# A change to a kernel

A Trainium2 kernel in raw Bass. Each change is traced through the code before it is run; then its result is given, and at the end why.

## The inputs

From the reference program:

~~~python
D_MODEL = 1024
BATCH = 1
SEQ = 512
DEPTH = 2
GRID_W = 64
CTX_LEN = 256
EPS = 1e-6
F_MIN = 1e-6
A_HEAD_DIM = 128
A_HEADS = D_MODEL // (2 * A_HEAD_DIM)
A_WIDTH = A_HEADS * A_HEAD_DIM
HGRN_CHUNK = 64
B_GROUPS = 4
B_WIDTH = D_MODEL - A_WIDTH
B_GROUP_DIM = B_WIDTH // B_GROUPS
B_CHUNK = 128
EV_IN = 5 * A_WIDTH + 2 * B_WIDTH
C_WIDTH = D_MODEL // 4
C_GROUPS = 4
C_GROUP_DIM = C_WIDTH // C_GROUPS
MLA_V_DIM = 128
MLA_HEADS = (D_MODEL - C_WIDTH) // MLA_V_DIM
MLA_NOPE = 128
MLA_ROPE = 64
MLA_QK = MLA_NOPE + MLA_ROPE
Q_LORA = 384
KV_LORA = 256
OD_IN = C_WIDTH + Q_LORA + KV_LORA + MLA_ROPE
ROPE_THETA = 10000.0
ATTN_BLOCK = 128
D_FF = 2816
CONV_W = 3
HEAD_DIM = 64
MIX_WIDTH = D_MODEL
A_HEADS_2 = MIX_WIDTH // 2 // HEAD_DIM
A_PATTERNS = ((128, 1), (512, 4), (2048, 16))
B_HEADS = MIX_WIDTH // 2 // (2 * HEAD_DIM)
C_HEADS = MIX_WIDTH // HEAD_DIM
C_KV_HEADS = C_HEADS // 4
C_HALF_WINDOW = 128
Q_BLOCK = 128
A_WIDTH_2 = A_HEADS_2 * HEAD_DIM
def setup_inputs(seed=0):
    out = dict(first_inputs(seed))
    for name, value in second_inputs(seed + 1).items():
        if name != "x":
            out[name + "_2"] = value
    return out
def setup_inputs(seed=0):
    import zlib
    import numpy as np
    out = dict(_drawn_inputs(seed))
    spreads = {}
    factors = {'ctx': 6.542,
     'norm_mix_w': 7.765,
     'norm_ffn_w': 6.514,
     'ev_onorm_w': 8.0,
     'ev_vnorm_w': 8.0,
     'ev_bs': 3.59,
     'od_qa_norm_w': 8.0,
     'od_w_qb': 2.852,
     'od_kva_norm_w': 8.0,
     'od_q_norm_w': 8.0,
     'od_k_norm_w': 8.0,
     'ffn_conv_b': 8.0,
     'ada_b_2': 4.487,
     'norm_g_2': 5.438,
     'diff_lq1_2': 8.0,
     'diff_lk1_2': 8.0,
     'diff_lq2_2': 8.0,
     'diff_lk2_2': 8.0,
     'diff_subln_g_2': 8.0,
     'c_sink_2': 5.434}
    for name, (base, spread) in spreads.items():
        noise = np.random.default_rng([zlib.crc32(name.encode()), seed]).standard_normal(out[name].shape)
        drawn = base * np.exp(spread * noise) if base else spread * noise
        out[name] = jnp.asarray(drawn.astype(out[name].dtype))
    for name, factor in factors.items():
        out[name] = (out[name] * factor).astype(out[name].dtype)
    return out
~~~

## The kernel

This version passes the check below. Parts that the changes do not touch are left out, as marked.

~~~python
from contextlib import ExitStack
import itertools
import numpy as np
import concourse.bass as bass
from concourse import mybir
F32 = mybir.dt.float32
F32R = mybir.dt.float32r
U32 = mybir.dt.uint32
ALU = mybir.AluOpType
ACT = mybir.ActivationFunctionType
AX = mybir.AxisListType
P = 128
D = 1024
KT = D // P
S = 512
CTX = 256
T = S + CTX
# ... lines 18 to 22 left out
HEADS_M = 6
# ... lines 24 to 43 left out
    at, out = 0, {}
# ... lines 45 to 52 left out
FIRST_MODS = 6
ADA_SLOTS = 4
ADA_BANK = 7
ROUND_MODS = (6, 5)
LATER = dict(up0=(0, 20), up1=(20, 8))
LATER_PER, LATER_FIRST = 4, 16
SPLIT = dict(
# ... lines 60 to 63 left out
for _name, (_k, _) in SPLIT.items():
    SPLIT_BEFORE[_name] = _n
    _n += _k
B8 = tuple(range(8))
B5 = tuple(range(5))
V_RUNS = dict(
    win0=((6, 2, 4, 256, 12, 6),), win1=((6, 2, 4, 256, 12, 6),), wmlp=((2, 2, 4, 256, 4, 6), (4, 2, 4, 256, 7, 6)),
    winE=((8, 4, 2, 512, 8, 4), (20, 4, 2, 512, 20, 4)), winC=((10, 2, 4, 256, 10, 4),),
# ... lines 72 to 77 left out
SUMS = dict(
# ... lines 79 to 81 left out
    n1=(4, B8), up0=(88, B8), down0=(12, B8),
    n2=(4, (5, 6)), n2d=(2, (7, 4)), winM=(11, B5), nlat=(7, (5, 6, 7)), qb=(9, B8), ropek=(1, (7,)), kvb=(21, B5), nqkM=(2, (5,)), nqk=(21, (6, 7)),
    fa=(4, (0, 1, 2, 3)), ropeq=(3, (0, 1, 2)), fb=(4, (3, 2, 4, 5)),
    mS=(24, (0, 2)), mT=(24, (4,)), mV=(6, (6,)), mL=(6, (7,)), woutM=(8, B8),
# ... lines 86 to 92 stand in the diff
    total, out = [0] * n_rings, {}
    for name, row in table.items():
        n, places = row[0], row[ring]
        out[name] = {b: total[b] for b in places}
# ... lines 97 to 100 left out
def bank_use(stage, k, loops=0):
# ... lines 102 to 119 left out
U_HALF = S // 2 + 2
U_SIZE = KT * 2 * U_HALF
PAIRS = dict(a=4, b=4, c=8)
PAIRS_BEFORE = dict(a=0, b=4, c=8)
UNITS_BEFORE = dict(a=0, b=16, c=32)
BANDED_ORDER = [8 * a + r + 4 * x for a in range(2) for r in range(4) for x in range(2)]
class Step:
# ... lines 127 to 132 left out
    def link(self, ins):
        self.eng.wait_ge(self.sem, self.mark(ins))
# ... lines 135 to 144 left out
def two_blocks(nc, dram, out):
    with ExitStack() as ctx:
# ... lines 147 to 162 left out
        small = sb("small", 96)
# ... lines 164 to 170 left out
        ARENA = 27292
        RING, HB = NSLOT * SLOT, KT * T
        def parts(name, at, *shape):
            with nc.sbuf_tensor(f"{name}_before", [P, at], F32), nc.sbuf_tensor(name, [P, *shape], F32R) as place:
                assert at + int(np.prod(shape)) <= RING + HB + ARENA
            return place[:]
# ... lines 177 to 187 stand in the diff
        YQ = parts("y_last", ARENA_AT + WK_AT + 7 * S, 2, KT // 2, T)
        YH, YLo = (parts(f"y{x}", ARENA_AT + x * KT * S, KT, S) for x in (0, 1))
        IN_W0 = parts("in_parts_w0", ARENA_AT + WK_AT, 7, S)
# ... lines 191 to 213 left out
        arena = sb("arena", ARENA)
        HL = Hbuf[:, 0:KT * S].rearrange("p (k n) -> p k n", k=KT)
# ... lines 216 to 222 left out
        def V(name, k=None):
            a, b = VECS_AT[name]
            return vecs[:, a:b] if k is None else vecs[:, a + k:a + k + 1]
        def carve(*shapes, at=0):
            views = []
            for shape in shapes:
                n = int(np.prod(shape))
                v = arena[:, at:at + n]
                if len(shape) > 1:
                    names = [f"d{i}" for i in range(len(shape))]
                    v = v.rearrange(f"p ({' '.join(names)}) -> p {' '.join(names)}",
                                    **dict(zip(names[1:], shape[1:])))
                views.append(v)
                at += n
            assert at <= ARENA, at
            return views
# ... lines 239 to 246 left out
        ident = C("ident")
# ... lines 248 to 277 left out
        y_hi, y_lo = sem("y_hi"), sem("y_lo")
        lat_scaled, lat_hi, lat_lo = sem("lat_scaled"), sem("lat_hi"), sem("lat_lo")
        g_hi, g_lo = sem("g_hi"), sem("g_lo")
        def bank_ap(stage, k):
            return ps[:, bank_use(stage, k)[0], :]
        def open_bank(eng, stage, k, loops=0):
            b, used = bank_use(stage, k, loops)
            if not (isinstance(used, int) and used == 0):
                eng.wait_ge(bank_free[b], used)
            return ps[:, b, :]
        def sums_done(ins, stage, k):
            ins.then_inc(bank_full[bank_use(stage, k)[0]], 1)
        def await_sums(eng, stage, k, loops=0):
            b, used = bank_use(stage, k, loops)
            eng.wait_ge(bank_full[b], used + 1)
            return ps[:, b, :]
        def taken(ins, stage, k):
            ins.then_inc(bank_free[bank_use(stage, k)[0]], 1)
        def await_taken(eng, stage, k, loops=0):
            b, used = bank_use(stage, k, loops)
            eng.wait_ge(bank_free[b], used + 1)
        def await_all_taken(eng, stage, n=None):
            n = SUMS[stage][0] if n is None else n
            for k in range(max(0, n - len(SUMS[stage][1])), n):
                await_taken(eng, stage, k)
        def split_use(stage, k, pairs=0):
            n = SPLIT_BEFORE[stage] + k
            return n % 2, pairs + n // 2
        def load_split(eng, stage, k, row, pairs=0):
# ... lines 307 to 331 left out
        def await_spent(eng, stage, k, pairs=None):
# ... lines 333 to 349 left out
        def split_hi(stage, k, pairs=0, spent=None):
# ... lines 351 to 358 left out
        def split_lo(stage, k, pairs=0):
# ... lines 360 to 366 left out
        def await_parts(eng, stage, k, pairs=0):
# ... lines 368 to 448 left out
        def mean(pe, stage, k, some=None):
# ... lines 450 to 510 left out
        def scale_tile(stage, k, j, tick=None):
# ... lines 512 to 535 left out
        def shift_high(stage, k, between=None):
# ... lines 537 to 656 left out
        def split_features(pe, stage, c, sums, g, kt, width, src, segs, ready=None, loops=0, pairs=0):
# ... lines 658 to 754 left out
        at = CONST_AT["masks"][0]
# ... lines 756 to 789 left out
        STEPS = hgrn_steps()
# ... lines 791 to 867 left out
        NM, LSUM, LINV, SKX = carve((2, 4, 2), (2, 4, 2), (2, 4, 2), (2, 4, 2), at=ARENA - 4 * P)
# ... lines 869 to 886 left out
        y_even = sem("y_even")
        m_max = sem("m_max")
# ... lines 889 to 896 stand in the diff
        e_bias = [sem("e_bias0"), sem("e_bias1")]
        e_p, e_mix = sem("e_p"), sem("e_mix")
        e_val = sem("e_val")
        e_inv = sem("e_inv")
        e_sink = sem("e_sink")
        SINKS = small[:, 24:40]
        lam_sem = sem("lam_sem")
        e_hi, e_low = sem("e_hi"), sem("e_low")
        LOW_CONST = in_fours(const[:, CONST_AT["masks"][0]:CONST_AT["masks"][0] + 4 * S])
        SCORE_ORDER_E = dict(winE=(2, 3, 0, 1, 4, 5, 6, 7, *range(12, 20)), winC=(2, 3, 0, 1, *range(4, 10)))
        def score_part(stage, g):
            if stage == "winE":
                x, k = divmod(g if g < 8 else g - 4, 4)
                return E_PARTS[x][:, k, :], (SQR, E_LOW_CONST, E_LOW_H, E_LOW_X)[x][:, k, :], 1.0 if x % 2 else 0.125
            if g >= 8:
                return C_PARTS[1][:, g - 8, :], E_LOW_X[:, g - 8, :], 1.0
            return C_PARTS[0][:, g, :], (E_LOW_CONST, E_LOW_H)[g // 4][:, g % 4, :], 0.125
# ... lines 914 to 917 left out
        def score_high(stage, g):
            high, _, scale = score_part(stage, g)
            if g < 2:
                await_taken(nc.scalar, stage, g)
                nc.scalar.activation(high, first_whole(stage, g), ACT.Copy).then_inc(e_hi, 1)
            else:
                bank = await_sums(nc.scalar, stage, g)
                nc.scalar.activation(high, bank[:, :], ACT.Copy, scale=scale).then_inc(e_hi, 1)
        def score_low(stage, g):
            high, low_, scale = score_part(stage, g)
            nc.vector.wait_ge(e_hi, score_no(stage, g) + 1)
            if g < 2:
                nc.vector.tensor_tensor(low_, first_whole(stage, g), high.bitcast(F32), ALU.subtract).then_inc(e_low, 1)
# ... lines 931 to 934 left out
        def key_tiles(kind, i):
            return range(4) if kind != "c" else range(max(0, i - 1), min(4, i + 2))
        def earlier(kind, u, lag):
            if u >= lag:
                return kind, u - lag
            return ("a", 4 * PAIRS["a"] + u - lag) if kind == "b" else None
        def turned_sum(kind, u, x):
            return u if kind == "b" else 2 * u + x
        def await_values(eng, kind, u):
            p, i = divmod(u, 4)
            if i == 3:
# ... lines 946 to 951 stand in the diff
            return E_T[:, u % 2, x, 0:len(key_tiles(kind, u % 4)), :]
        def column(tile, kind, u, x):
            p, i = divmod(u, 4)
            return tile[:, (PAIRS_BEFORE[kind] + p) % 2, i, x:x + 1]
        ITEMS = dict(
            n0=modulated(0, 0, (0, 1), "n0"), ro0=readout_items(0), ro1=readout_items(1), n1=modulated(0, 1, (0, 1), "n1"),
            n2=modulated(1, 0, (0, 1), "n2"), nlat=lat_items(), nqk=qk_items(), n3=modulated(1, 1, (0,), "n3"),
            n4=modulated2(0, "n4"), nB=subln_items(), n5=modulated2(1, "n5"), n6=final_items(),
# ... lines 960 to 988 left out
        def _(sp):
            sp.dma_start(vecs[:, :], dram["vecs"]).then_inc(const_in, 16)
# ... lines 991 to 1035 left out
            def late_pair(stage, q):
                first, _ = LATER[stage]
                m = LATER_PER * first + 2 * q
                for x in range(2):
                    if not (isinstance(q, int) and m == 0):
                        sp.wait_ge(late_used, m + (x - 1))
                    sp.dma_start(LATE_W[x], dram["late_w"][m + x]).then_inc(late_full[x], 16)
            def load_up(stage):
                n, pairs, lag = SPLIT[stage][0], 2 * LATER[stage][1], 3 if stage == "up0" else 7
                for k in range(lag + 1):
                    load_split(sp, stage, k, k)
                    if k == 3 and stage == "up0":
                        for s in range(2):
                            await_sums(sp, *mean_sum("n1", s))
# ... lines 1050 to 1077 left out
            def tables(kind, pairs):
                for p in pairs:
                    pp = PAIRS_BEFORE[kind] + p
                    if pp >= 2:
# ... lines 1082 to 1088 stand in the diff
                    continue
                if stage in LATER:
                    load_up(stage)
# ... lines 1092 to 1099 left out
                        sp.dma_start(M_TS[h][other, :].bitcast(F32), M_TLOW[h // 2][mine, :].bitcast(F32)).then_inc(rot_in[h], 16)
                if stage == "winE":
                    with sp.Fori(0, 4) as i:
# ... lines 1103 to 1109 stand in the diff
                        load_split(sp, stage, k, i * 2 + k, i)
                if n % 2:
                    load_split(sp, stage, n - 1, n - 1)
                if stage == "winM":
                    await_all_taken(sp, "down0")
                    await_sums(sp, "winM", 1)
                    for name, to in (("cos", M_COS), ("sin", M_SIN)):
                        sp.dma_start(to, dram[name]).then_inc(m_tab, 16)
                    for name, to in (("cc", M_CC), ("dft", M_DFT)):
                        sp.dma_start(to, dram[name]).then_inc(m_dft, 16)
# ... lines 1120 to 1126 stand in the diff
                    for k in range(2):
                        load_split(sp, "woutC", k, k)
                    tables("c", range(2, 8))
            for k in range(0, KT, 2):
                sp.wait_ge(y_out, k + 2)
                sp.dma_start(out[:, k:k + 2, :], HL[:, k:k + 2, :]).then_inc(out_done, 16)
            sp.wait_ge(out_done, 16 * (KT // 2))
        @block.tensor
        def _(pe):
            def mod_sums(g):
                if g:
                    pe.wait_ge(ada_row, g)
                for half in range(2):
# ... lines 1140 to 1152 left out
                    ins.then_inc(ada_sums if half else ada_half, 1)
# ... lines 1154 to 1194 left out
                def scores(n):
                    w = n % 2
                    def full(x, ka, qa):
                        bank = open_bank(pe, SS, score_sum(n, x)).rearrange("p (h c t) -> p h c t", h=2, c=2)
                        for h in range(2):
                            for c in range(2):
                                ins = nc.tensor.matmul(bank[:, h, c, :], WK[:, w, ka, h, c, :], WK[:, w, qa, h, c, :],
                                                       start=True, stop=True)
                        sums_done(ins, SS, score_sum(n, x))
                    pe.wait_ge(hg_ops, 3 * (6 * r + n) + 1)
                    full(LEAVES, LK, LQ)
                    pe.wait_ge(hg_ops, 3 * (6 * r + n) + 2)
                    full(FINEST, NL - 1, NL - 1)
                    back = STEPS[n][0]
                    bank = open_bank(pe, SS, score_sum(n, WIDER)).rearrange("p (h c t) -> p h c t", h=2, c=2)
                    for l, m in enumerate(LEVELS[:NL - 1]):
                        for at in range(0, P, 2 * m):
                            k0, q0 = (at + m, at) if back else (at, at + m)
                            rows = slice(k0, k0 + m) if m >= 32 else slice(at, at + 2 * m)
                            for h in range(2):
                                for c in range(2):
                                    ins = nc.tensor.matmul(bank[rows, h, c, q0:q0 + m], WK[:, w, l, h, c, rows],
                                                           WK[:, w, l, h, c, q0:q0 + m], start=True, stop=True,
                                                           skip_group_check=True)
                    sums_done(ins, SS, score_sum(n, WIDER))
                    pe.wait_ge(hg_ops, 3 * (6 * r + n) + 3)
                    bank = open_bank(pe, SK, keys_sum(n)).rearrange("p (h c t) -> p h c t", h=2, c=2)
                    for h in range(2):
                        for c in range(2):
                            ins = nc.tensor.transpose(bank[:, h, c, :], WK[:, w, LD, h, c, :], ident)
                    sums_done(ins, SK, keys_sum(n))
# ... lines 1226 to 1444 left out
            def m_scores(u):
# ... lines 1446 to 1451 left out
                _, qh, ql = (x[:, i * P:(i + 1) * P] for x in m_parts("q", h))
# ... lines 1453 to 1487 left out
            for u in range(24 + 3):
# ... lines 1489 to 1496 left out
                if 3 <= u:
                    m_values(u - 3)
                if u >= 6 and u % 4 == 2:
# ... lines 1500 to 1505 stand in the diff
                    split_values(pe, "winE", c, h_tok_parts("n4"))
# ... lines 1507 to 1580 stand in the diff
                for m in range(2):
                    bank = bank_ap("woutE", 2 * first + m) if x else open_bank(pe, "woutE", 2 * first + m)
# ... lines 1583 to 1593 left out
                        ins = MM(bank[:, :], wl[:, cols], hi, start=False, stop=end, skip_group_check=True)
                    if x:
# ... lines 1596 to 1603 stand in the diff
            half_sums(1)
            for h in range(4):
# ... lines 1606 to 1611 left out
            for c in range(2, 20):
                if c in (10, 11):
                    split_values(pe, "winC", c, h_tok_parts("n5"))
# ... lines 1615 to 1622 stand in the diff
        @block.scalar
        def _(act):
# ... lines 1625 to 1627 left out
            A(cs[:, :, 8], V("c"), ACT.Silu).then_inc(cs_ready, 1)
            A(cs[:, :, 9], V("cc"), ACT.Silu).then_inc(cs_ready, 1)
            act.wait_ge(lb_step, 3)
            A(small[:, 72:80], small[:, 72:80], ACT.Exp)
            A(small[:, 3:5], small[:, 1:3], ACT.Exp).then_inc(lam_sem, 1)
            def mod_row(g):
                act.wait_ge(ada_sums, g + 1)
                cols = tiles_of(g) * P
                A(ADA_ROW[:, g % 3, 0:cols], ps[:, ADA_BANK, 0:cols], ACT.Copy).then_inc(ada_row, 1)
# ... lines 1637 to 1651 left out
            def y_high(y, to, n):
                for k in range(KT):
                    A(to[:, k, :], y[:, k, 0:n], ACT.Copy).then_inc(y_hi, 1)
# ... lines 1655 to 1933 left out
            def part_keys(first, last):
                for what, x in M_PARTED[first:last]:
# ... lines 1936 to 1944 left out
                    whole, high, _ = m_parts(what, x)
                    if what == "t":
                        A(high[0], whole, ACT.Copy)
                        A(high[1][64:128, :], whole[64:128, :], ACT.Copy).then_inc(qk_hi, 1)
                    else:
                        A(high, whole, ACT.Copy).then_inc(qk_hi, 1)
            part_keys(0, 4)
            for u in range(26):
# ... lines 1953 to 1956 left out
                if u < 24:
# ... lines 1958 to 1964 left out
                    A(M_P[:, u % 3, :], ps[:, b:b + 2, :].rearrange("p b n -> p (b n)")[:, 0:T], ACT.Exp,
                      bias=NM[:, h % 2, i, 0:1], scale=float(192 ** -0.5),
                      accum_out=LSUM[:, h % 2, i, 0:1]).then_inc(m_exp, 1)
# ... lines 1968 to 1978 left out
            await_all_taken(act, "mL")
            await_all_taken(act, "fb")
            y_high(YM, YH, S)
            out_squares("woutM", "n3", "up1", 1)
            deferred_shift("n3")
# ... lines 1984 to 1989 stand in the diff
                    for c in range(2):
                        score_high("winE", c)
# ... lines 1992 to 2032 stand in the diff
            split_hi("woutE", 3)
            for k in range(KT // 2, KT):
                act.wait_ge(y_ready, k + 1)
                A(YH[:, k, :], HL[:, k, :], ACT.Copy).then_inc(y_hi, 1)
# ... lines 2037 to 2044 left out
            for g in range(2, 20):
                ahead("winC", g)
                if g == 4:
                    for c in range(2):
                        score_high("winC", c)
                if g < 10:
                    score_high("winC", g)
# ... lines 2052 to 2057 stand in the diff
            await_all_taken(act, "cL")
            y_high(HL, YH, S)
            out_squares("woutC", "n6", None, 1)
        @block.gpsimd
        def _(pool):
            TT = nc.gpsimd.tensor_tensor
            def differences(r, n, between=None):
                d, chunks, _ = STEPS[n]
# ... lines 2066 to 2077 left out
                TT(wk(w, LQ).rearrange("p h (x e) -> p h x e", e=LEAF), by_leaf,
                   mids.to_broadcast([P, 2, CTX // LEAF, LEAF]), ALU.subtract).then_inc(hg_diff, 1)
# ... lines 2080 to 2184 left out
        def _(dve):
            step = Step(dve, dve_step)
            TT, TS, STT = nc.vector.tensor_tensor, nc.vector.tensor_scalar, nc.vector.scalar_tensor_tensor
# ... lines 2188 to 2581 left out
            for c in range(2):
# ... lines 2583 to 2590 left out
                TT(YM[:, c, 0:HALF], even[:, 0:HALF], odd, ALU.add).then_inc(y_even, 1)
# ... lines 2592 to 2600 left out
            def m_inverse(h):
                dve.wait_ge(m_exp, 4 * h + 4)
                nc.vector.reciprocal(LINV[:, h % 2, :, 0], LSUM[:, h % 2, :, 0]).then_inc(m_inv, 1)
            def m_out(h):
                bank = await_sums(dve, "mV", h)
                taken(nc.vector.tensor_copy(YM[:, 2 + h, :], bank[:, :]), "mV", h)
                inv = await_sums(dve, "mL", h)
# ... lines 2608 to 2625 left out
            for v, g0 in ((E_VA, 8), (E_VB, 20)):
                for g in SCORE_ORDER_E["winE"][0:8] if g0 == 8 else SCORE_ORDER_E["winE"][8:]:
                    score_low("winE", g)
                for j in range(4):
# ... lines 2630 to 2714 stand in the diff
                await_taken(dve, *spread_sum("nB", h))
                TT(HL[:, 4 + h, :], HL[:, 4 + h, :], E_G[:, 4 + h, :], ALU.mult).then_inc(y_ready, 1)
# ... lines 2717 to 2723 left out
            for g in SCORE_ORDER_E["winC"]:
                score_low("winC", g)
            for j in range(2):
                bank = await_sums(dve, "winC", 10 + j)
# ... lines 2728 to 2735 stand in the diff
            for j in range(KT):
                scale_tile("n6", 0, j, y_out)
def shape_tables():
# ... lines 2739 to 2764 left out
    inv = (f(10000.0) ** (-np.arange(0, 32, 2, dtype=f) / f(32))).astype(f)
# ... lines 2766 to 2828 left out
        for first, n, per, width, _, _ in runs:
# ... lines 2830 to 2866 left out
    dram = {k: nc.dram_tensor(k + "_dram", v.shape, F32, kind="ExternalInput").ap() for k, v in arrays.items()}
# ... lines 2868 to 2872 left out
~~~

## The check

Each version is built for the chip and then run in the instruction-level simulator with its race detector on. The run must end, and the outputs must be finite and agree with the reference within bounds. A version can fail by a data race, a semaphore race, a deadlock, NaN or inf, wrong values, a read of memory that it has not written, or a refusal by the build. The simulator fills memory that was never written with NaN and refuses most reads of bytes that still belong to an earlier tile.

## Change 1, to the kernel above

~~~diff
--- before.py
+++ after.py
@@ -86,7 +86,7 @@
     n3=(2, (6, 7)), n3d=(2, (4, 5)), up1=(44, (0, 1, 2, 3)), down1=(8, B8),
     n4=(2, (2, 3)), n4d=(2, (4, 5)), winE=(32, B8), aS=(32, (0, 1, 2, 3)), aT=(32, (4, 5)), aV=(4, (6,)), aL=(4, (7,)),
     bS=(32, (0, 1, 2, 3)), bT=(16, (4, 5)), bV=(4, (6,)), bL=(4, (7,)), nB=(5, (6, 7)), woutE=(8, B8),
-    n5=(2, (6, 7)), n5d=(2, (4, 5)), winC=(20, B8), cS=(64, (0, 1, 2, 3)), cT=(64, (4, 5)), cV=(8, (6,)), cL=(8, (7,)), woutC=(8, B8),
+    n5=(2, (6, 7)), n5d=(2, (4, 5)), winC=(20, B8), cS=(64, (4, 5, 6, 7)), cT=(64, (0, 1)), cV=(8, (2,)), cL=(8, (3,)), woutC=(8, B8),
     n6=(2, B8),
 )
 def uses(table, n_rings, ring):
@@ -177,11 +177,11 @@
         H_AT, ARENA_AT = RING, RING + HB
         WHR, WLR = parts("w_high", 2 * D, 2, D), parts("w_low", 4 * D, 2, D)
         HH = (parts("h_high", H_AT, KT, S), parts("h_ctx_high", H_AT + KT * S, KT, CTX))
-        LOW_AT = dict(n1=24 * T, n2=15 * T, n3=24 * T, n4=32 * S + 64, n5=32 * S + 64)
+        LOW_AT = dict(n1=24 * T, n2=15 * T, n3=24 * T, n4=20608, n5=24 * S + 64)
         LOW = {at: (parts(f"h_low{at}", ARENA_AT + at, KT, S), parts(f"h_ctx_low{at}", ARENA_AT + at + KT * S, KT, CTX))
                for at in sorted(set(LOW_AT.values()))}
-        U_AT = dict(n2=(24 * T, 24 * T + U_SIZE), n3=(16 * S, 16 * S + U_SIZE), n4=(24 * S, 32 * S + 64 + KT * S),
-                    n5=(16 * S, 16 * S + U_SIZE))
+        U_AT = dict(n2=(24 * T, 24 * T + U_SIZE), n3=(16 * S, 16 * S + U_SIZE), n4=(24 * S, 32 * S + 64),
+                    n5=(16 * S, 34 * S))
         UNS = {x: [parts(f"unscaled{x}{j}", ARENA_AT + at, KT, 2, U_HALF) for j, at in enumerate(ats)] for x, ats in U_AT.items()}
         WK_AT = 18 * T
         YP = parts("y_first", H_AT, 2, KT // 2, T)
@@ -889,8 +889,9 @@
         m_exp = sem("m_exp")
         m_val = sem("m_val")
         m_inv = sem("m_inv")
-        (E_QA, E_KA, E_VA, E_QB, E_KB, E_VB, E_G, E_SP, E_T, E_BIAS) = carve(
-            (4, S), (4, S), (4, 4, P), (4, S), (4, S), (4, 4, P), (8, S), (6, S), (2, 2, 4, P), (2, 2 * 896))
+        (E_QA, E_KA, E_VA, E_QB, E_KB, E_VB, E_G, BIAS0, E_SP, E_T, BIAS1) = carve(
+            (4, S), (4, S), (4, 4, P), (4, S), (4, S), (4, 4, P), (8, S), (2 * 896,), (6, S), (2, 2, 4, P), (2 * 896,))
+        E_BIAS = (BIAS0, BIAS1)
         (C_Q, C_K, C_V, C_G) = carve((8, S), (2, S), (4, 2, P), (8, S))
         BIAS_N = dict(a=896, b=896, c=384)
         BIAS_PAIR = dict(a=2 * 896, b=896, c=2 * 384)
@@ -946,6 +947,9 @@
                 await_sums(eng, kind + "V", p)
             else:
                 eng.wait_ge(e_val, 3 * (PAIRS_BEFORE[kind] + p) + i + 1)
+        EARLY_UNITS = 2
+        def units_of(*kinds):
+            return [(kind, u) for kind in kinds for u in range(4 * PAIRS[kind])]
         def scores_place(kind, u, x):
             return E_SP[:, (2 * (UNITS_BEFORE[kind] + u) + x) % 6, 0:P * len(key_tiles(kind, u % 4))]
         def turned_place(kind, u, x):
@@ -1082,7 +1086,7 @@
                         k2 = kind if p >= 2 else "a" if kind == "b" else "b"
                         p2 = pp - 2 - PAIRS_BEFORE[k2]
                         await_taken(sp, k2 + "S", 8 * p2 + 7)
-                    sp.dma_start(E_BIAS[:, pp % 2, 0:BIAS_PAIR[kind]], dram["bias_" + kind][p])\
+                    sp.dma_start(E_BIAS[pp % 2][:, 0:BIAS_PAIR[kind]], dram["bias_" + kind][p])\
                         .then_inc(e_bias[pp % 2], 16)
             for stage, (n, _) in SPLIT.items():
                 if stage in ("win0", "win1", "wmlp"):
@@ -1103,7 +1107,7 @@
                         for k in range(2):
                             load_split(sp, stage, k, i * 2 + k, i)
                     await_sums(sp, "winE", 1)
-                    tables("a", range(2))
+                    tables("a", range(1))
                     first = 8
                 with sp.Fori(first // 2, n // 2) as i:
                     for k in range(2):
@@ -1120,7 +1124,8 @@
                 if stage == "winE":
                     for k in range(2):
                         load_split(sp, "woutE", k, k)
-                    tables("a", range(2, 4))
+                    await_sums(sp, "winE", 31)
+                    tables("a", range(1, 4))
                     tables("b", range(4))
                     tables("c", range(2))
                 if stage == "winC":
@@ -1500,6 +1505,77 @@
                     m_norms((u - 6) // 4)
             project_out("woutM", YH, YLo, (0,), 8)
             ffn(1, (0,), "n3", "n4")
+            VALUES = dict(a=E_VA, b=E_VB, c=C_V)
+            QUERIES_KEYS = dict(a=("winE", 0, 4), b=("winE", 12, 16), c=("winC", 0, 8))
+            own_keys = lambda kind: 4 if kind == "c" else 1
+            def scores(kind, u):
+                p, i = divmod(u, 4)
+                kts = key_tiles(kind, i)
+                a, b = kts[0] * P, (kts[-1] + 1) * P
+                banks = [open_bank(pe, kind + "S", 2 * u + x)[:, 0:b - a] for x in range(2)]
+                stage, q0, k0 = QUERIES_KEYS[kind]
+                own = own_keys(kind)
+                (qh, ql, _), (kh, kl, _) = score_part(stage, q0 + p), score_part(stage, k0 + p // own)
+                for j, (q, k) in enumerate(((qh, kh), (ql, kh), (qh, kl))):
+                    for x in range(2):
+                        o = 64 * x
+                        ins = nc.tensor.matmul(banks[x], q[o:o + 64, i * P:(i + 1) * P], k[o:o + 64, a:b],
+                                               start=(j == 0), stop=(j == 2))
+                        if j == 2:
+                            sums_done(ins, kind + "S", 2 * u + x)
+            def turn(kind, u):
+                for x in range(1 if kind == "b" else 2):
+                    if kind == "b":
+                        pe.wait_ge(e_mix, u + 1)
+                    else:
+                        pe.wait_ge(e_p, 2 * (UNITS_BEFORE[kind] + u) + x + 1)
+                    bank = open_bank(pe, kind + "T", turned_sum(kind, u, x))
+                    probs = scores_place(kind, u, x)
+                    for j in range(len(key_tiles(kind, u % 4))):
+                        ins = nc.tensor.transpose(bank[:, j * P:(j + 1) * P], probs[:, j * P:(j + 1) * P], ident)
+                    sums_done(ins, kind + "T", turned_sum(kind, u, x))
+            def values(kind, u):
+                p, i = divmod(u, 4)
+                kts = key_tiles(kind, i)
+                sets = range(1 if kind == "b" else 2)
+                for x in sets:
+                    await_taken(pe, kind + "T", turned_sum(kind, u, x))
+                bank = open_bank(pe, kind + "V", p) if i == 0 else bank_ap(kind + "V", p)
+                for j, t in enumerate(kts):
+                    for x in sets:
+                        half = slice(0, P) if kind == "b" else slice(64 * x, 64 * x + 64)
+                        ins = nc.tensor.matmul(bank[half, i * P:(i + 1) * P], VALUES[kind][:, t, p // own_keys(kind), half],
+                                               turned_place(kind, u, x)[:, j, :],
+                                               start=(j == 0), stop=(j == len(kts) - 1))
+                if i == 3:
+                    sums_done(ins, kind + "V", p)
+                else:
+                    ins.then_inc(e_val, 1)
+            def norms(kind, p):
+                pp = PAIRS_BEFORE[kind] + p
+                pe.wait_ge(e_inv, pp + 1)
+                bank = open_bank(pe, kind + "L", p)
+                for i in range(4):
+                    for x in range(1 if kind == "b" else 2):
+                        half = slice(0, P) if kind == "b" else slice(64 * x, 64 * x + 64)
+                        m = half.stop - half.start
+                        ins = nc.tensor.matmul(bank[half, i * P:(i + 1) * P],
+                                               LINV[:, pp % 2, i, x:x + 1].to_broadcast([P, m]), ident,
+                                               start=True, stop=True)
+                sums_done(ins, kind + "L", p)
+            def attention(*kinds):
+                units = units_of(*kinds)
+                n = len(units)
+                for s in range(EARLY_UNITS, n + 3):
+                    if s < n:
+                        scores(*units[s])
+                    if s < n + 2:
+                        turn(*units[s - 2])
+                    if s >= 3:
+                        values(*units[s - 3])
+                    if s >= 6 and s % 4 == 2:
+                        kind, u = units[s - 3]
+                        norms(kind, u // 4)
             unscaled_two(pe, "n4")
             for c in range(2, 32):
                 if c // 4 in (2, 5):
@@ -1507,74 +1583,10 @@
                 else:
                     split_features(pe, "winE", c, "winE", c, KT, P, h_parts("n4"), (0,),
                                    ready=h_there(pe, "n4") if c == 2 else None)
-            await_all_taken(pe, "winE")
-            pe.wait_ge(e_low, 2)
-            def attention(kind):
-                n = 4 * PAIRS[kind]
-                VT, stage, q0, k0 = dict(a=(E_VA, "winE", 0, 4), b=(E_VB, "winE", 12, 16), c=(C_V, "winC", 0, 8))[kind]
-                own = 4 if kind == "c" else 1
-                def scores(u):
-                    p, i = divmod(u, 4)
-                    kts = key_tiles(kind, i)
-                    a, b = kts[0] * P, (kts[-1] + 1) * P
-                    banks = [open_bank(pe, kind + "S", 2 * u + x)[:, 0:b - a] for x in range(2)]
-                    (qh, ql, _), (kh, kl, _) = score_part(stage, q0 + p), score_part(stage, k0 + p // own)
-                    for j, (q, k) in enumerate(((qh, kh), (ql, kh), (qh, kl))):
-                        for x in range(2):
-                            o = 64 * x
-                            ins = nc.tensor.matmul(banks[x], q[o:o + 64, i * P:(i + 1) * P], k[o:o + 64, a:b],
-                                                   start=(j == 0), stop=(j == 2))
-                            if j == 2:
-                                sums_done(ins, kind + "S", 2 * u + x)
-                def turn(u):
-                    for x in range(1 if kind == "b" else 2):
-                        if kind == "b":
-                            pe.wait_ge(e_mix, u + 1)
-                        else:
-                            pe.wait_ge(e_p, 2 * (UNITS_BEFORE[kind] + u) + x + 1)
-                        bank = open_bank(pe, kind + "T", turned_sum(kind, u, x))
-                        probs = scores_place(kind, u, x)
-                        for j in range(len(key_tiles(kind, u % 4))):
-                            ins = nc.tensor.transpose(bank[:, j * P:(j + 1) * P], probs[:, j * P:(j + 1) * P], ident)
-                        sums_done(ins, kind + "T", turned_sum(kind, u, x))
-                def values(u):
-                    p, i = divmod(u, 4)
-                    kts = key_tiles(kind, i)
-                    sets = range(1 if kind == "b" else 2)
-                    for x in sets:
-                        await_taken(pe, kind + "T", turned_sum(kind, u, x))
-                    bank = open_bank(pe, kind + "V", p) if i == 0 else bank_ap(kind + "V", p)
-                    for j, t in enumerate(kts):
-                        for x in sets:
-                            half = slice(0, P) if kind == "b" else slice(64 * x, 64 * x + 64)
-                            ins = nc.tensor.matmul(bank[half, i * P:(i + 1) * P], VT[:, t, p // own, half],
-                                                   turned_place(kind, u, x)[:, j, :],
-                                                   start=(j == 0), stop=(j == len(kts) - 1))
-                    if i == 3:
-                        sums_done(ins, kind + "V", p)
-                    else:
-                        ins.then_inc(e_val, 1)
-                def norms(p):
-                    pp = PAIRS_BEFORE[kind] + p
-                    pe.wait_ge(e_inv, pp + 1)
-                    bank = open_bank(pe, kind + "L", p)
-                    for i in range(4):
-                        for x in range(1 if kind == "b" else 2):
-                            half = slice(0, P) if kind == "b" else slice(64 * x, 64 * x + 64)
-                            m = half.stop - half.start
-                            ins = nc.tensor.matmul(bank[half, i * P:(i + 1) * P],
-                                                   LINV[:, pp % 2, i, x:x + 1].to_broadcast([P, m]), ident,
-                                                   start=True, stop=True)
-                    sums_done(ins, kind + "L", p)
-                for u in range(n + 3):
-                    if u < n:
-                        scores(u)
-                    if 2 <= u < n + 2:
-                        turn(u - 2)
-                    if u >= 3:
-                        values(u - 3)
-                    if u >= 6 and u % 4 == 2:
-                        norms((u - 6) // 4)
+                if c == 28:
+                    pe.wait_ge(e_low, 2)
+                    for u in range(EARLY_UNITS):
+                        scores("a", u)
             def half_sums(c):
                 x, first = divmod(c, 3)
                 wh, wl = await_parts(pe, "woutE", c)
@@ -1596,8 +1608,7 @@
                         sums_done(ins, "woutE", 2 * first + m)
                 if not x:
                     ins.then_inc(half_spent, 1)
-            attention("a")
-            attention("b")
+            attention("a", "b")
             half_sums(0)
             for h in range(4):
                 mean(pe, "nB", h)
@@ -1615,8 +1626,10 @@
                 else:
                     split_features(pe, "winC", c, "winC", c, KT, P, h_parts("n5"), (0,),
                                    ready=h_there(pe, "n5") if c == 2 else None)
-            await_all_taken(pe, "winC")
-            pe.wait_ge(e_low, 4)
+                if c == 16:
+                    pe.wait_ge(e_low, 4)
+                    for u in range(EARLY_UNITS):
+                        scores("c", u)
             attention("c")
             project_out("woutC", YH, YLo, (0,), 20)
             means(pe, "n6")
@@ -1984,6 +1997,40 @@
             ffn(1, (0,), "n4")
             down_squares("n4")
             deferred_shift("n4")
+            def exponentials(kind, u):
+                p, i = divmod(u, 4)
+                pp = PAIRS_BEFORE[kind] + p
+                if i == 0 and pp >= 2:
+                    act.wait_ge(e_inv, pp - 1)
+                for x in range(2):
+                    await_taken(act, kind + "S", 2 * u + x)
+                    at = scores_place(kind, u, x)
+                    A(at, at, ACT.Exp, scale=-1.0, bias=column(NM, kind, u, x),
+                      accum_out=column(LSUM, kind, u, x)).then_inc(e_p, 1)
+            def turned_first(kind, u):
+                if earlier(kind, u, 2):
+                    await_values(act, *earlier(kind, u, 2))
+                k = turned_sum(kind, u, 0)
+                bank = await_sums(act, kind + "T", k)
+                to = turned_place(kind, u, 0)
+                taken(A(to, bank[:, 0:to.shape[1] * P].rearrange("p (t n) -> p t n", n=P), ACT.Copy),
+                      kind + "T", k)
+            def attention(*kinds):
+                units = units_of(*kinds)
+                n = len(units)
+                for s in range(EARLY_UNITS, n + 2):
+                    if s < n:
+                        exponentials(*units[s])
+                    if kinds == ("c",) and s % 4 == 0 and s:
+                        p = s // 4 - 1
+                        act.wait_ge(e_sink, 2 * p + 1)
+                        A(SKX[:, p % 2, :, :], SKX[:, p % 2, :, :], ACT.Exp).then_inc(e_sink, 1)
+                    if s < n and units[s][0] == "b" and 6 <= units[s][1] < 10:
+                        k = units[s][1] - 6
+                        if k == 0:
+                            await_taken(act, "aL", 3)
+                        A(YH[:, k, :], HL[:, k, :], ACT.Copy).then_inc(y_hi, 1)
+                    turned_first(*units[s - 2])
             for g in range(2, 32):
                 ahead("winE", g)
                 if g == 4:
@@ -1992,41 +2039,14 @@
                 if g >= 24:
                     bank = await_sums(act, "winE", g)
                     taken(A(E_G[:, g - 24, :], bank[:, :], ACT.Silu), "winE", g)
+                    if g == 28:
+                        for u in range(EARLY_UNITS):
+                            exponentials("a", u)
                 elif g in SCORE_ORDER_E["winE"]:
                     score_high("winE", g)
             split_hi("woutE", 0)
             split_hi("woutE", 1)
-            def attention(kind):
-                n = 4 * PAIRS[kind]
-                for u in range(n + 2):
-                    if u < n:
-                        p, i = divmod(u, 4)
-                        pp = PAIRS_BEFORE[kind] + p
-                        if i == 0 and pp >= 2:
-                            act.wait_ge(e_inv, pp - 1)
-                        for x in range(2):
-                            await_taken(act, kind + "S", 2 * u + x)
-                            at = scores_place(kind, u, x)
-                            A(at, at, ACT.Exp, scale=-1.0, bias=column(NM, kind, u, x),
-                              accum_out=column(LSUM, kind, u, x)).then_inc(e_p, 1)
-                    if kind == "c" and u % 4 == 0 and u:
-                        p = u // 4 - 1
-                        act.wait_ge(e_sink, 2 * p + 1)
-                        A(SKX[:, p % 2, :, :], SKX[:, p % 2, :, :], ACT.Exp).then_inc(e_sink, 1)
-                    if kind == "b" and 6 <= u < 10:
-                        if u == 6:
-                            await_taken(act, "aL", 3)
-                        A(YH[:, u - 6, :], HL[:, u - 6, :], ACT.Copy).then_inc(y_hi, 1)
-                    if u >= 2:
-                        if earlier(kind, u - 2, 2):
-                            await_values(act, *earlier(kind, u - 2, 2))
-                        k = turned_sum(kind, u - 2, 0)
-                        bank = await_sums(act, kind + "T", k)
-                        to = turned_place(kind, u - 2, 0)
-                        taken(A(to, bank[:, 0:to.shape[1] * P].rearrange("p (t n) -> p t n", n=P), ACT.Copy),
-                              kind + "T", k)
-            attention("a")
-            attention("b")
+            attention("a", "b")
             load_table(ROOT)
             split_hi("woutE", 2)
             root("nB", 0)
@@ -2052,6 +2072,9 @@
                 elif g >= 12:
                     bank = await_sums(act, "winC", g)
                     taken(A(C_G[:, g - 12, :], bank[:, :], ACT.Silu), "winC", g)
+                    if g == 16:
+                        for u in range(EARLY_UNITS):
+                            exponentials("c", u)
             split_hi("woutC", 0)
             split_hi("woutC", 1)
             attention("c")
@@ -2630,85 +2653,88 @@
                     bank = await_sums(dve, "winE", g0 + j)
                     taken(nc.vector.tensor_copy(v[:, j, :, :], bank[:, :].rearrange("p (q n) -> p q n", n=P)),
                           "winE", g0 + j)
-            def attention(kind, gates):
-                n = 4 * PAIRS[kind]
-                def negate_and_bound(u, x):
-                    p, i = divmod(u, 4)
-                    pp = PAIRS_BEFORE[kind] + p
-                    kts = key_tiles(kind, i)
-                    at = 384 - P * i if kind != "c" else P * (kts[0] - i + 1)
-                    at += 0 if kind == "b" else x * BIAS_N[kind]
-                    if i == 0:
-                        dve.wait_ge(e_bias[pp % 2], 16 * (pp // 2 + 1))
-                    if earlier(kind, u, 3):
-                        k3, u3 = earlier(kind, u, 3)
-                        if not (k3 == "b" and x):
-                            await_sums(dve, k3 + "T", turned_sum(k3, u3, x))
-                    bank = await_sums(dve, kind + "S", 2 * u + x)
-                    to = scores_place(kind, u, x)
-                    m = to.shape[-1]
-                    init = 3.0e38 if kind != "c" else SINKS[:, 2 * p + x:2 * p + x + 1]
-                    taken(nc.vector.tensor_tensor_reduce(
-                        to, bank[:, 0:m], E_BIAS[:, pp % 2, at:at + m], -1.0, init,
-                        ALU.add, ALU.min, column(NM, kind, u, x)), kind + "S", 2 * u + x)
-                def mix(u):
-                    dve.wait_ge(e_p, 2 * (UNITS_BEFORE[kind] + u) + 2)
-                    c, p = column(SKX, kind, u, 0), [scores_place(kind, u, x) for x in range(2)]
-                    step.link(nc.vector.reciprocal(c, column(LSUM, kind, u, 1)))
-                    step.link(STT(c, column(LSUM, kind, u, 0), small[:, 5:6], c, ALU.mult, ALU.mult))
-                    STT(p[0], p[1], c, p[0], ALU.mult, ALU.add).then_inc(e_mix, 1)
-                def turned(u):
-                    if earlier(kind, u, 2):
-                        await_values(dve, *earlier(kind, u, 2))
-                    k = turned_sum(kind, u, 1)
-                    bank = await_sums(dve, kind + "T", k)
-                    to = turned_place(kind, u, 1)
-                    taken(nc.vector.tensor_copy(to, bank[:, 0:to.shape[1] * P].rearrange("p (t n) -> p t n", n=P)),
-                          kind + "T", k)
-                def sinks(p):
-                    await_taken(dve, kind + "S", 8 * p + 7)
-                    TT(SKX[:, p % 2, :, :], NM[:, p % 2, :, :],
-                       V("sink")[:, 2 * p:2 * p + 2].unsqueeze(1).to_broadcast([P, 4, 2]), ALU.add).then_inc(e_sink, 1)
-                def inverse(p):
-                    pp = PAIRS_BEFORE[kind] + p
-                    dve.wait_ge(e_p, 2 * (UNITS_BEFORE[kind] + 4 * p) + 8)
-                    total = LSUM[:, pp % 2, :, :]
-                    if kind == "c":
-                        dve.wait_ge(e_sink, 2 * p + 2)
-                        total = SKX[:, pp % 2, :, :]
-                        step.link(TT(total, total, LSUM[:, pp % 2, :, :], ALU.add))
-                    nc.vector.reciprocal(LINV[:, pp % 2, :, :], total).then_inc(e_inv, 1)
-                def gated(p):
-                    bank = await_sums(dve, kind + "V", p)
-                    y = HL[:, (4 if kind == "b" else 0) + p, :]
-                    if kind == "b":
-                        ins = nc.vector.tensor_copy(y, bank[:, :])
-                    else:
-                        ins = TT(y, bank[:, :], gates[:, p, :], ALU.mult)
-                    taken(ins, kind + "V", p)
-                    inv = await_sums(dve, kind + "L", p)
-                    await_taken(dve, kind + "V", p)
-                    taken(TT(y, y, inv[:, :], ALU.mult), kind + "L", p)
-                for u in range(n + 4):
-                    if u >= 7 and u % 4 == 3:
-                        gated((u - 7) // 4)
-                    if u < n:
+            def negate_and_bound(kind, u, x):
+                p, i = divmod(u, 4)
+                pp = PAIRS_BEFORE[kind] + p
+                kts = key_tiles(kind, i)
+                at = 384 - P * i if kind != "c" else P * (kts[0] - i + 1)
+                at += 0 if kind == "b" else x * BIAS_N[kind]
+                if i == 0:
+                    dve.wait_ge(e_bias[pp % 2], 16 * (pp // 2 + 1))
+                if earlier(kind, u, 3):
+                    k3, u3 = earlier(kind, u, 3)
+                    if not (k3 == "b" and x):
+                        await_sums(dve, k3 + "T", turned_sum(k3, u3, x))
+                bank = await_sums(dve, kind + "S", 2 * u + x)
+                to = scores_place(kind, u, x)
+                m = to.shape[-1]
+                init = 3.0e38 if kind != "c" else SINKS[:, 2 * p + x:2 * p + x + 1]
+                taken(nc.vector.tensor_tensor_reduce(
+                    to, bank[:, 0:m], E_BIAS[pp % 2][:, at:at + m], -1.0, init,
+                    ALU.add, ALU.min, column(NM, kind, u, x)), kind + "S", 2 * u + x)
+            def mix(kind, u):
+                dve.wait_ge(e_p, 2 * (UNITS_BEFORE[kind] + u) + 2)
+                c, p = column(SKX, kind, u, 0), [scores_place(kind, u, x) for x in range(2)]
+                step.link(nc.vector.reciprocal(c, column(LSUM, kind, u, 1)))
+                step.link(STT(c, column(LSUM, kind, u, 0), small[:, 5:6], c, ALU.mult, ALU.mult))
+                STT(p[0], p[1], c, p[0], ALU.mult, ALU.add).then_inc(e_mix, 1)
+            def turned(kind, u):
+                if earlier(kind, u, 2):
+                    await_values(dve, *earlier(kind, u, 2))
+                k = turned_sum(kind, u, 1)
+                bank = await_sums(dve, kind + "T", k)
+                to = turned_place(kind, u, 1)
+                taken(nc.vector.tensor_copy(to, bank[:, 0:to.shape[1] * P].rearrange("p (t n) -> p t n", n=P)),
+                      kind + "T", k)
+            def sinks(kind, p):
+                await_taken(dve, kind + "S", 8 * p + 7)
+                TT(SKX[:, p % 2, :, :], NM[:, p % 2, :, :],
+                   V("sink")[:, 2 * p:2 * p + 2].unsqueeze(1).to_broadcast([P, 4, 2]), ALU.add).then_inc(e_sink, 1)
+            def inverse(kind, p):
+                pp = PAIRS_BEFORE[kind] + p
+                dve.wait_ge(e_p, 2 * (UNITS_BEFORE[kind] + 4 * p) + 8)
+                total = LSUM[:, pp % 2, :, :]
+                if kind == "c":
+                    dve.wait_ge(e_sink, 2 * p + 2)
+                    total = SKX[:, pp % 2, :, :]
+                    step.link(TT(total, total, LSUM[:, pp % 2, :, :], ALU.add))
+                nc.vector.reciprocal(LINV[:, pp % 2, :, :], total).then_inc(e_inv, 1)
+            def gated(kind, p):
+                bank = await_sums(dve, kind + "V", p)
+                y = HL[:, (4 if kind == "b" else 0) + p, :]
+                if kind == "b":
+                    ins = nc.vector.tensor_copy(y, bank[:, :])
+                else:
+                    ins = TT(y, bank[:, :], (E_G if kind == "a" else C_G)[:, p, :], ALU.mult)
+                taken(ins, kind + "V", p)
+                inv = await_sums(dve, kind + "L", p)
+                await_taken(dve, kind + "V", p)
+                taken(TT(y, y, inv[:, :], ALU.mult), kind + "L", p)
+            def attention(stage, *kinds):
+                units = units_of(*kinds)
+                n = len(units)
+                for s in range(n + 4):
+                    if s == 7:
+                        await_all_taken(dve, stage)
+                    if s >= 7 and s % 4 == 3:
+                        kind, u = units[s - 7]
+                        gated(kind, u // 4)
+                    if s < n:
                         for x in range(2):
-                            negate_and_bound(u, x)
-                    if kind == "c" and 4 <= u <= n and u % 4 == 0:
-                        sinks(u // 4 - 1)
-                    if kind == "b" and 1 <= u <= n:
-                        mix(u - 1)
-                    if kind != "b" and 2 <= u < n + 2:
-                        turned(u - 2)
-                    if u >= 5 and u % 4 == 1:
-                        inverse((u - 5) // 4)
+                            negate_and_bound(*units[s], x)
+                    if stage == "winC" and 4 <= s <= n and s % 4 == 0:
+                        sinks("c", s // 4 - 1)
+                    if 1 <= s <= n and units[s - 1][0] == "b":
+                        mix(*units[s - 1])
+                    if 2 <= s < n + 2 and units[s - 2][0] != "b":
+                        turned(*units[s - 2])
+                    if s >= 5 and s % 4 == 1:
+                        kind, u = units[s - 5]
+                        inverse(kind, u // 4)
             def low_part(k):
                 dve.wait_ge(y_hi, 16 + k + 1)
                 TT(YLo[:, k, :], HL[:, k, :], YH[:, k, :].bitcast(F32), ALU.subtract).then_inc(y_lo, 1)
-            await_all_taken(dve, "winE")
-            attention("a", E_G)
-            attention("b", E_G)
+            attention("winE", "a", "b")
             invert("nB", 0)
             for h in range(4):
                 scale("nB", h)
@@ -2728,8 +2754,7 @@
                 taken(nc.vector.tensor_copy(C_V[:, 2 * j:2 * j + 2, :, :],
                                             bank[:, :].rearrange("p (t q n) -> p t q n", t=2, q=2)), "winC", 10 + j)
             step.link(TS(SINKS, V("sink"), -1.0, None, ALU.mult))
-            await_all_taken(dve, "winC")
-            attention("c", C_G)
+            attention("winC", "c")
             y_low(HL, YH, YLo, S, 24)
             add_out("woutC", (0,), lambda k, s: mod2[:, 1, 16 + k:17 + k], "n6")
             invert("n6", 0)
~~~

### Trace

1. The hunks in order:
 - `SUMS`: `cS` moves to banks 4-7, `cT` to 0-1, `cV` to 2, `cL` to 3.
 - `LOW_AT` and `U_AT`: the n4 and n5 places in the arena move.
 - `carve`: `E_BIAS` becomes `BIAS0` (before `E_SP`) and `BIAS1` (at the end).
 - `EARLY_UNITS = 2` and `units_of` are new.
 - SP: `E_BIAS[pp % 2][:, ...]`; only a-pair 0 is loaded early, and pairs 1.. after `await_sums(sp, "winE", 31)`.
 - PE: helpers take `kind`; a and b run as one list of units; units 0 and 1 are scored at `c == 28` (winE) and `c == 16` (winC).
 - ACT: exponentials of units 0 and 1 at `g == 28` and `g == 16`.
 - DVE: one loop over units, with `await_all_taken(dve, stage)` at `s == 7`.

2. PSUM banks. winE sums 28..31 of 32 over `B8` sit in banks 4..7, and `aS` uses 0..3. `open_bank` for `aS` 0..3 therefore waits for winE 24..27 to be taken, which ACT does before `g == 28`. In winC, c = 16..19 sit in banks 0..3 and `cS` 0..3 in banks 4..7, last held by winC 12..15. ACT takes these before `g == 16`. The counts come from `uses`, which follows the table. Can an early score share a bank with a projection? No: the two sets are disjoint.

3. Deadlock around the early units. PE at `c == 28` waits for `e_low` 2, which DVE raises first in `score_low`. ACT at `g == 28` takes the gate sum, then needs `aS` 0..3 taken by DVE. DVE gets there after `E_VB`, winE 20..23, all of which PE has finished. PE at c = 29..31 opens banks 5..7, last held by 21..23, which DVE takes before its unit 0. SP loads pair 0 after winE 1, so `e_bias[0]` reaches 16. No cycle appears. At `c == 16`, DVE needs winC 10 and 11 and the low parts, all earlier on PE; again no cycle.

4. Loop ends, a with b, n = 32. PE: s = 2 gives scores(a2) and turn(a0); s = 6 gives `norms` on unit 3, p = 0; s = 18 gives unit 15, a p = 3; s = 34 gives unit 31, b p = 3. DVE: `inverse` at s = 5 takes unit 0, and at s = 33 unit 28, b p = 3; `gated` at s = 35 takes unit 28. ACT: s = 33 turns unit 31. For c alone n = 32 as well, and the sink step at s = 32 gives p = 7. All indices are in range.

5. Arena words under the new `carve`. `E_QA` 0, `E_KA` 2048, `E_VA` 4096, `E_QB` 6144, `E_KB` 8192, `E_VB` 10240, `E_G` 12288, `BIAS0` 16384..18176, `E_SP` 18176..21248, `E_T` 21248..23296, `BIAS1` 23296..25088. `NM` starts at 27292 - 512 = 26780, above all of it.

6. n4 against this layout. `U_SIZE` = 8·2·258 = 4128. The unscaled places are 12288..16416 and 16448..20576; the low parts are 20608..24704. `BIAS0` overlaps only unscaled data, which `unscaled_two` consumes for sums 0 and 1; SP waits for winE 1. Do the early units touch the live low parts? Units 0 and 1 use `E_SP` slots 0..3, 18176..20224, below 20608. Unit 2 uses slots 4 and 5, to 21248, but its `aS` sums follow c = 31 on PE, and the Trainium skill says matmuls complete in program order. `BIAS1` is loaded after winE 31. This half closes.

7. `s == 7` on DVE. `gated` writes `HL`, on top of the n4 high parts in `Hbuf`. The wait for all winE sums stands in front of the first `gated`, in the same iteration. Closed.

8. n5 against this layout. `n5=(16 * S, 34 * S)`: unscaled data at 8192..12320 and 17408..21536. `LOW_AT` n5 = 24·512 + 64 = 12352, shape (KT, S) = 4096 words, so the low parts occupy 12352..16448. `BIAS0` begins at 16384. Do the low parts and `BIAS0` share words? Yes, 16384..16448: 64 words, the last 64 tokens of k = 7. What is in `BIAS0` then?

9. `tables("c", range(2))` comes before the winC stage. For p = 0, pp = 8, k2 = "b", p2 = 8 - 2 - 4 = 2, so SP waits for `bS` 23 to be taken and starts the DMA into `E_BIAS[0][:, 0:768]`, words 16384..17152. That is during b's last pair. The n5 low parts are written only after woutE, so the table is issued first and must survive until c pair 0. The start 34·S = 17408 clears those 768 words; the low parts do not.

10. Is the DMA's write ordered with the write of the low parts? The completion goes to `e_bias[0]`, the fifth increment, value 80. The printed wait for 80 is `dve.wait_ge(e_bias[pp % 2], 16 * (pp // 2 + 1))` with pp = 8, in `negate_and_bound("c", 0, 0)`, after `score_low` for winC, hence after the n5 low parts were written. SP waits for issue conditions only. The Trainium skill's DMA page says that only the full completion increment shows that the data has landed. So the printed lines show no order between the DMA and the writer of the n5 low parts, nor between the DMA and PE's winC reads of k = 7 low parts. In the old layout the n5 low parts were 16448..20544 and the biases 21504..25088: disjoint.

11. Are the lost words also read? For c, i = 1 gives kts[0] = 0, at = 128·(0 - 1 + 1) = 0, and m = 384: columns 0..383 of set x = 0, so columns 0..63 are read. Even with the DMA long landed, pair 0's scores in units 1..3 would use low parts of h in place of biases. Those are finite. The writing lines of the split are left out, but PE reads all KT low tiles through `h_parts("n5")`, so those tiles are written in full.

12. Weighing. Banks, loop ends, waits and the n4 places hold. The 64-word overlap of n5's low parts with `BIAS0` is certain from the constants. It brings a pair of writes on the same bytes for which the printed lines show no order, and which the race detector likely meets at the overlap, before any output is compared; wrong values would follow if the pair were somehow taken as ordered. The forecast is a data race, with wrong values the alternative.

Verdict before the run: it fails with a data race (chance of passing: 6 in 100).

### Result

The version read memory that it had not written, or went out of bounds.

~~~text
RuntimeError: Attempt to read data for sbuf tensor arena (id: 142) accessed memory that's potentially conflicting with
  - h_low12352 (line 174, 
~~~

## Trying a fix

Step 8 found this overlap and step 11 its read: `h_low12352` is n5's low parts, words 12352 to 16448, and the `arena` read likely is unit c1's x = 0 bias from word 16384. The c tables need 768 words clear of both 16448 and the unscaled place at 17408.

~~~diff
--- before.py
+++ after.py
@@ -896,4 +896,5 @@
         BIAS_N = dict(a=896, b=896, c=384)
         BIAS_PAIR = dict(a=2 * 896, b=896, c=2 * 384)
+        BIAS_FROM = dict(a=0, b=0, c=64)
         e_bias = [sem("e_bias0"), sem("e_bias1")]
         e_p, e_mix = sem("e_p"), sem("e_mix")
@@ -1087,5 +1088,6 @@
                         p2 = pp - 2 - PAIRS_BEFORE[k2]
                         await_taken(sp, k2 + "S", 8 * p2 + 7)
-                    sp.dma_start(E_BIAS[pp % 2][:, 0:BIAS_PAIR[kind]], dram["bias_" + kind][p])\
+                    b0 = BIAS_FROM[kind]
+                    sp.dma_start(E_BIAS[pp % 2][:, b0:b0 + BIAS_PAIR[kind]], dram["bias_" + kind][p])\
                         .then_inc(e_bias[pp % 2], 16)
             for stage, (n, _) in SPLIT.items():
@@ -2659,5 +2661,5 @@
                 kts = key_tiles(kind, i)
                 at = 384 - P * i if kind != "c" else P * (kts[0] - i + 1)
-                at += 0 if kind == "b" else x * BIAS_N[kind]
+                at += BIAS_FROM[kind] + (0 if kind == "b" else x * BIAS_N[kind])
                 if i == 0:
                     dve.wait_ge(e_bias[pp % 2], 16 * (pp // 2 + 1))
~~~

With the offset of 64, c tables in `BIAS0` fill words 16448 to 17216, between the low parts' end and 17408; in `BIAS1` they fill 23360 to 24128, clear of n5. DMA and reader shift together, up to column 832 of 1792, and no buffer moves or grows. The waits stay as they were. The remaining risk is a second fault that the stopped run hid, such as an early c unit meeting an alias in a left-out line. Chance of passing: 82 in 100.

The patched version passed the check.

The run confirms that with c's tables shifted 64 words the refused read is gone and no second fault shows; it was not run on a chip. The patch cures the fault: load and read shift together, with no wait added and no part of the change given up. That c unit 1 was the refused read remains an inference. `BIAS1` shares no words with n5's places, so its shift was not needed there, and no run tested it alone.

## Why change 1 failed

The rule is stated with the check: the simulator "refuses most reads of bytes that still belong to an earlier tile". Before the change the n5 low parts and the bias tables had separate words, so a table loaded ahead of winC stayed whole until its last use; no wait protected it.

A chip would be harmed too: with the DMA landed first, scores use low parts as biases.

The trace in hindsight. Steps 8, 9 and 11 reached the overlap and even the read at columns 0..63. The error is the forecast of step 12, and step 11, whose statements hold, left a question out. Step 11 says that the scores "would use low parts of h in place of biases" and that these "are finite", without asking whether the simulator would allow that read. Step 12 then assumed that the race detector would meet the pair of writes "before any output is compared", and never set the refused read among the candidates. The check's text and the constants of step 8 would have shown it.

Step 10's missing order rests on the printed waits alone, and the run reported no race; whether left-out lines order the DMA is not shown. It concerns the same 64 words, which c's tables no longer use in the patched version.

To carry over. When arena places move, compare each new interval with every named tile over the same words, and follow a prefetched table from its load to its last read. If another tile's write falls between, check for a refused read in this simulator as well as for a race, before wrong values.
